# One retention and HGRN layer step over prompt and sample tokens

A Trainium2 kernel in Tile, and a series of changes to it. Each change is traced through the code, then its result is given.

The kernel projects 2048 prompt tokens through split high and low float32r weights and eight sample tokens through split or plain F32 weights, using seven-product block multiplication (`CHAIN`) for most of the prompt's value, query, key and gate matrices. A first loop over `TOK` produces these matrices in `v_pair`, and the `after` lists interleave decode work and the retention recurrence of `r_steps` with the products. A second loop over `order` runs the HGRN projections and recurrences by halves, reusing the SBUF of the closed `vq` and `abp` pools. Matmuls accumulate in PSUM, the vector and scalar engines evacuate it, and intermediate results travel through DRAM tiles such as `o_dram` and `qt_dram`. Tracked dependencies between tile accesses supply all semaphores, and each pool slot passes to a new tile only after every accessor of the old one.

## The inputs

The reference program's inputs, by name, type and shape:

~~~text
x_prompt: float32 [1, 2048, 1024]
x_sample: float32 [8, 1, 1024]
state_ret: float32 [1, 8, 4, 128, 128]
state_hgrn: float32 [1, 8, 4, 128, 128]
norm_g: float32 [1, 1024]
w_in: float32 [1, 1024, 4096]
ret_norm_g: float32 [1, 512]
hg_norm_g: float32 [1, 512]
hg_lb: float32 [2, 512]
w_out: float32 [1, 1024, 1024]
final_norm_g: float32 [1024]
~~~

## The kernel

This version passes the check below. Parts that the changes do not touch are left out, as marked.

~~~python
from contextlib import ExitStack
import numpy as np
import concourse.bass as bass
import concourse.tile as tile
from concourse import mybir
from concourse._compat import with_exitstack
from concourse.masks import make_identity
F32 = mybir.dt.float32
F32R = mybir.dt.float32r
U8 = mybir.dt.uint8
AF = mybir.ActivationFunctionType
ALU = mybir.AluOpType
PSUM = bass.MemoryType.PSUM
DRAM = bass.MemoryType.DRAM
P = 128
D = 1024
KT = D // P
T = 2048
HALF = T // 2
NB = 8
NH = 4
CH = HALF // P
GW = 512
EPS = 1e-6
KSCALE = P ** -0.5
GAMMA = [1.0 - 2.0 ** (-5 - h) for h in range(NH)]
LEVELS = [1, 2, 4, 8, 16, 32, 64]
SMALL = [1, 2, 4, 8, 16]
PACK = dict(gk=4, gkd=4, epsg=4, ng=8, hg_lb=8, id32=32, xs_t=64, lmask=16 * len(SMALL), causal=P)
PACK_AT = {n: sum(list(PACK.values())[:i]) for i, n in enumerate(PACK)}
PACK_W = sum(PACK.values())
AHEAD = 1
RQ, RK, RV, RG, HQ, HF, HI, HG = range(8)
@with_exitstack
def step_kernel(ctx, tc, a, out):
    nc = tc.nc
    pe, act, dve, pool, sp = nc.tensor, nc.scalar, nc.vector, nc.gpsimd, nc.sync
    const = ctx.enter_context(tc.tile_pool(name="const", bufs=1))
    sm = ctx.enter_context(tc.tile_pool(name="sm", bufs=2))
    xp = ctx.enter_context(tc.tile_pool(name="xp", bufs=1))
    wp = ctx.enter_context(tc.tile_pool(name="wp", bufs=3))
    rawp = ctx.enter_context(tc.tile_pool(name="rawp", bufs=6))
    ps_pj = ctx.enter_context(tc.tile_pool(name="ps_pj", bufs=2, space=PSUM))
    ps_lv = ctx.enter_context(tc.tile_pool(name="ps_lv", bufs=2, space=PSUM))
    ps_o = ctx.enter_context(tc.tile_pool(name="ps_o", bufs=2, space=PSUM))
    ps_tr = ctx.enter_context(tc.tile_pool(name="ps_tr", bufs=2, space=PSUM))
    dr = ctx.enter_context(tc.tile_pool(name="dr", bufs=1, space=DRAM))
    o_dram = dr.tile([8, P, T], F32, tag="o_dram", name="o_dram")
    d_dram = dr.tile([8, NB, P], F32, tag="d_dram", name="d_dram")
    vd_dram = dr.tile([2, NB, GW], F32, tag="vd_dram", name="vd_dram")
    vg_dram = [
        [[dr.tile([CH, P, GW], F32, tag=f"{x}{n}{ty}", name=f"{x}{n}{ty}") for ty in range(2)] for n in range(2)]
        for x in ("v_dram", "qg_dram", "kg_dram")
    ]
    qt_dram = dr.tile([2 * CH, P, GW], F32, tag="qt_dram", name="qt_dram")
    dg_dram = dr.tile([8, NB, P], F32, tag="dg_dram", name="dg_dram")
    a_dram = [dr.tile([P, KT, 2 * P], F32, tag=f"a_dram{p}", name=f"a_dram{p}") for p in range(8)]
    s_dram = [dr.tile([2, P, 2, 4, P], F32, tag=f"s_dram{p}", name=f"s_dram{p}") for p in range(8)]
    w_sums_dram = [
        {op: dr.tile([P, 4, GW], F32, tag=f"ws{n}{op}", name=f"ws{n}{op}") for op in ("T1", "T2", "T3", "T4")}
        for n in range(3)
    ]
    ident = const.tile([P, P], F32, name="ident")
    make_identity(nc, ident)
    ones = const.tile([P, P], F32, name="ones")
    pool.memset(ones, 1.0)
    mhalf = const.tile([P, 8], F32, name="mhalf")
    pool.memset(mhalf, -0.5)
    wu = ps_tr.tile([P, P], F32, tag="tr", name="wu")
    for n in range(14):
        pe.matmul(wu, ones, ones, start=True, stop=True)
    zero = const.tile([P, 24], F32, name="zero")
    dve.memset(zero, 0.0)
    warm = const.tile([P, 1], F32, name="warm")
    act.activation(warm, zero[:, 0:1], AF.Sigmoid)
    g_in = const.tile([P, KT], F32, name="g_in")
    sp.dma_start(g_in, a["norm_g"])
    pk = const.tile([P, PACK_W], F32, name="pk")
    def packed(name):
        o = PACK_AT[name]
        return pk[:, o : o + PACK[name]]
# ... lines 82 to 84 left out
    lbd = const.tile([P, NH], F32, name="lbd")
    lb = const.tile([P, NH], F32, name="lb")
    lb1 = const.tile([P, NH], F32, name="lb1")
    lmask = const.tile([P, len(SMALL) * 16], U8, name="lmask")
    rs_all = const.tile([P, T // P], F32, name="rs_all")
    rsd = const.tile([NB, 2], F32, name="rsd")
    const.tile([P, 56], F32, name="fill")
    dq, dk, df = (const.tile([P, 8, NB], F32, name=f"d{n}") for n in "qkf")
    def rsqrt_mean(dst, src, n, eps):
        pool.tensor_scalar(dst, src, 1.0 / n, eps, op0=ALU.mult, op1=ALU.add)
        pool.tensor_tensor(dst, dst, mhalf[: dst.shape[0], : dst.shape[1]], op=ALU.pow)
    def hi_lo(h, l, src):
        act.activation(h, src, AF.Copy)
        dve.tensor_tensor(l, src, h.bitcast(F32), op=ALU.subtract)
    def split(r, name):
        h = wp.tile([P, D], F32R, tag="wh", name=name + "h")
        l = wp.tile([P, D], F32R, tag="wl", name=name + "l")
        hi_lo(h, l, r)
        return h, l
    def behind(f):
# ... lines 105 to 110 left out
        with ExitStack() as es:
            for i in last.values():
                es.enter_context(tc.issue_after(i))
            f()
    order = [(half, h) for half in range(2) for h in range(NH)]
    want = [g * NH + h for half, h in order for g in (HF, HQ)]
    w_ready = []
    w_used = [0]
    def w_load():
        if len(w_ready) < len(want):
            n, j = len(w_ready), want[len(w_ready)]
            r = rawp.tile([P, D], F32, tag="raw", name=f"wr{n}")
            sp.dma_start(r, a["w_in"][j])
            w_ready.append(split(r, f"w{n}_"))
    def w_next(j):
        n = w_used[0]
        assert want[n] == j
        while len(w_ready) <= n:
            w_load()
        w_used[0] += 1
        return w_ready[n]
    x_cur = {}
    x0p = []
    def x_alloc(blk):
        pl = x0p[0] if blk % 2 else xp
        x_cur[blk] = tuple(pl.tile([P, KT, 528], F32R, tag=f"x{t}{1 - blk % 2}", name=f"x{t}{blk}") for t in "hl")
    def x_load(blk, kp):
        r = rawp.tile([P, 2, 512], F32, tag="raw", name=f"xr{blk}{kp}")
        for j in range(2):
            sp.dma_start(
                r[:, :, j * 256 : j * 256 + 256], a_dram[2 * blk + j][:, 2 * kp : 2 * kp + 2]
            )
        return r
    def x_split(blk, kp, r):
        xh, xl = x_cur[blk]
        kk = slice(2 * kp, 2 * kp + 2)
        hi_lo(xh[:, kk, :512], xl[:, kk, :512], r)
    V_ORDER = [4, 5, 6, 7, 2, 3, 0, 1]
    TOK = V_ORDER + [1, 2, 4, 5, 3, 6, 7, 0] + list(range(8))
    N_V = len(V_ORDER)
    vctx = ExitStack()
    vq = vctx.enter_context(tc.tile_pool(name="vq", bufs=1))
    actx = ExitStack()
    abp = actx.enter_context(tc.tile_pool(name="abp", bufs=1, side="right"))
    ablk = [abp.tile([P, 6, 4, P], F32R, tag=f"ab{t}", name=f"ab_{t}") for t in "hl"]
    a21 = [[abp.tile([P, 4, P], F32R, tag=f"z{t}{n}", name=f"a21{t}{n}") for t in "hl"] for n in range(2)]
    side = [xp.tile([P, KT, 528], F32R, tag=f"x{t}1", name=f"wv_{t}") for t in "hl"]
    Bop = {}
    for n, op in enumerate(("B21", "B11")):
        Bop[op] = [
            t.rearrange("p k n -> p (k n)")[:, n * 2048 : n * 2048 + 2048].rearrange("p (k n) -> p k n", k=4)
            for t in side
        ]
    for op in ("T2", "T3", "T1", "B22", "T4"):
        Bop[op] = [vq.tile([P, 4, GW], F32R, tag=op + t, name=op + t) for t in "hl"]
    b12 = [[wp.tile([P, 2, GW], F32R, tag="w" + t, name=f"B12{t}{n}") for n in range(2)] for t in "hl"]
    def wv(op, k):
        if op == "B12":
            return [t[k // 2][:, k % 2] for t in b12]
        return [t[:, k] for t in Bop[op]]
    bank_n = [0]
    def bank(shape, name, at=None):
        if at is not None:
            return ((ps_pj, ps_lv)[at]).tile(shape, F32, tag=("pj", "lv")[at], name=name)
        pl, tag = ((ps_pj, "pj"), (ps_lv, "lv"), (ps_o, "o"), (ps_tr, "tr"))[(0, 1, 2, 0, 1, 2, 3)[bank_n[0] % 7]]
        bank_n[0] += 1
        return pl.tile(shape, F32, tag=tag, name=name)
    xr = {}
    def tok_load(i):
        p = TOK[i]
        xr[i] = [rawp.tile([P, 4, 2 * P], F32, tag="raw", name=f"xr{i}{j}") for j in range(2)]
# ... lines 182 to 184 left out
        if spooled(i):
            sraw[i] = [rawp.tile([P, 2, 4, P], F32, tag="raw", name=f"S{n}_{i}") for n in range(2)]
            for n, r in enumerate(sraw[i]):
                sp.dma_start(r, s_dram[p][n])
    def spooled(i):
        return i >= 2 * N_V or (i >= N_V and TOK[i] not in TOK[:2])
    def same(i):
        return 0 < i < len(TOK) and TOK[i] == TOK[i - 1]
    def slot(i):
        return (i - sum(same(n) for n in range(i + 1))) % 2
    def stats(i):
        p = V_ORDER[i]
        ms = sm.tile([P, 4], F32, tag="ms", name=f"ms{p}")
        for j in range(2):
            c = 2 * p + j
            for h in range(2):
                r = vq.tile([P, GW], F32, tag="xn", name=f"xn{c}{h}", bufs=2)
# ... lines 202 to 207 left out
    def spread_dg(i):
        t = vq.tile([P, GW], F32, tag="rk", name=f"dg{i}")
        dgs[i] = [t[:, :P], t[:, P : 2 * P]]
        for dg, c in zip(dgs[i], (2 * TOK[i], 2 * TOK[i] + 1)):
            dve.tensor_scalar(dg, ident, rs_all[:, c : c + 1], None, op0=ALU.mult)
    def spread(i):
        pt = ps_tr.tile([P, 2, P], F32, tag="tr", name=f"prs{i}")
        for j, dg in enumerate(dgs[i]):
            pe.matmul(pt[:, j], ones, dg, start=True, stop=True)
        dst = vq.tile([P, GW], F32, tag="rq", name=f"rb{i}")[:, :256]
# ... lines 218 to 220 left out
    def tok_ops(i):
# ... lines 222 to 238 left out
        ta, tb = (rawp.tile([P, 2, 4, P], F32, tag="raw", name=f"S{n}_{i}") for n in range(2))
# ... lines 240 to 260 left out
    def v_out(n, c, ty, src):
        half, cc = divmod(c, CH)
        sp.dma_start(vg_dram[n][half][ty][cc], src)
    PRODUCTS = [("A11", "B11"), ("A12", "B21"), ("S2", "T2"), ("S3", "T3"), ("S1", "T1"), ("S4", "B22"), ("A22", "T4")]
# ... lines 265 to 269 left out
    CHAIN = [("A11", "B11", "a"), ("A12", "B21", "b"), ("S2", "T2", "a"), ("S1", "T1", "c"),
             ("S3", "T3", "a"), ("S4", "B22", "c"), ("A22", "T4", "a")]
    def turn(dst, src, cs, name):
        x = src.rearrange("p (h two d) -> p h two d", two=2, d=64)
        y = dst.rearrange("p (h two d) -> p h two d", two=2, d=64)
        t1, t2 = (vq.tile([P, GW], F32, tag="xn", name=f"t{n}{name}", bufs=2) for n in range(2))
# ... lines 276 to 287 left out
    def rot_load(i):
        rot[i] = vq.tile([P, 2, P], F32, tag="rot", name=f"rot{i}")
        sp.dma_start(rot[i], a["rot"][TOK[i]])
    rot = {}
    def v_pair(i, after):
# ... lines 293 to 295 left out
        def keep(tag, ps):
            box[tag] = vq.tile([P, GW], F32, tag="u2" if tag == "u2" else "s1", name=f"{tag}_{i}")
            act.activation(box[tag], ps, AF.Copy)
        def emit(c, ty, ps, plus):
            key = n_set == 2 and ty == 0
            if key:
                pl, tag = (abp, "zh0") if c % 2 else (vq, "rk")
                o = pl.tile([P, GW], F32, tag=tag, name=f"rk{c}")
                rk[c] = o
            else:
                o = vq.tile([P, GW], F32, tag="vo", name=f"vo{i}{c}{ty}", bufs=3)
# ... lines 307 to 320 left out
            if n_set == 1 and ty == 0:
                q_wait.append((c, o))
            elif not key:
                v_out(n_set, c, ty, o)
# ... lines 325 to 351 left out
    def q_flip():
        c, o = q_wait.pop()
        pt = ps_tr.tile([P, 4, P], F32, tag="tr", name=f"pqt{c}")
        for h in range(NH):
            pe.transpose(pt[:, h], o[:, h * P : (h + 1) * P], ident)
        t = vq.tile([P, GW], F32, tag="vo", name=f"qt{c}", bufs=3)
# ... lines 358 to 360 left out
    def tok_load0(i, k0):
        tag = {0: "s1", 4: "u2", 2: "rv", 6: "vo"}[k0]
        r = vq.tile([P, GW], F32, tag=tag, name=f"x0r{i}{k0}", bufs=3 if tag == "vo" else 1)
        x0r[i, k0] = r.rearrange("p (k t) -> p k t", k=2)
        sp.dma_start(x0r[i, k0], a["x_t"][V_ORDER[i], :, k0 : k0 + 2])
# ... lines 366 to 377 left out
    def wv_load(k, cuts=1):
        pl, tag = {3: (wp, "wh"), 7: (wp, "wl")}.get(k, (rawp, "raw"))
        wr[k] = pl.tile([P, 2, GW], F32, tag=tag, name=f"wvr{k}")
# ... lines 381 to 386 left out
    def wv_split(k):
        for ty in range(2):
            h, l = wv(f"B{k // 4 + 1}{ty + 1}", k % 4)
            hi_lo(h, l, wr[k][:, ty])
# ... lines 391 to 396 left out
    def wv_comb(k):
        for op, r in w_sums(wr[k], wr[k + 4]):
            h, l = wv(op, k)
            hi_lo(h, l, r)
    def wg_load(n, k):
        for kk in (k, k + 4):
            wr[kk] = rawp.tile([P, 2, GW], F32, tag="raw", name=f"wgr{n}{kk}")
            sp.dma_start(wr[kk].rearrange("p g n -> p (g n)"), a[f"w_{n}"][kk])
    pgd = {}
    def wg_decode(n, k):
        if n not in pgd:
            pgd[n] = ps_o.tile([P, 256], F32, tag="o", name=f"pgd{n}")
        for kk in (k, k + 4):
            four(pgd[n], xs[:, kk], wr[kk].rearrange("p a b -> p (a b)"), kk == 0, kk == KT - 1)
    def wg_spool(n, k):
        for op, r in w_sums(wr[k], wr[k + 4]):
            sp.dma_start(w_sums_dram[n][op][:, k], r)
    def wg_decode_out(n):
        t, u = (vq.tile([NB, GW], F32, tag="vo", name=f"gd{n}{ty}", bufs=3) for ty in range(2))
        for ty, x in enumerate((t, u)):
            for m in range(2):
                j = 2 * ty + m
                act.activation(x[:, m * 256 : m * 256 + 256], pgd[n][32 * j : 32 * j + NB], AF.Copy)
        sg = vq.tile([NB, GW], F32, tag="rg", name=f"gds{n}")
        act.activation(sg, u, AF.Sigmoid)
        dve.tensor_tensor(u, u, sg, op=ALU.mult)
        hd = NH * (n - 1)
        sp.dma_start(dg_dram[hd : hd + NH].rearrange("u b d -> b u d"), u.rearrange("b (u d) -> b u d", d=P))
        r = vq.tile([NB, GW], F32, tag="rv", name=f"gdr{n}")
        rotd = vq.tile([NB, GW], F32, tag="rk", name=f"rotd{n}")[:, :P]
        sp.dma_start(rotd, a["rotd"])
        turn(r, t, rotd, f"d{n}")
        dec_rot[n] = r
    dec_rot = {}
    def wg_decode_turn(n):
        pt = ps_tr.tile([P, NH, NB], F32, tag="tr", name=f"pdr{n}")
        for h in range(NH):
            pe.transpose(pt[:, h], dec_rot[n][:, h * P : (h + 1) * P], ident[:NB, :NB])
        act.activation((None, dq, dk)[n][:, :NH], pt, AF.Copy)
    wg_raw = {}
    def wg_fetch(m, op):
        wg_raw[op] = []
        g_sums = w_sums_dram[m]
        if op not in g_sums:
            k0, c0 = 4 * (int(op[1]) - 1), GW * (int(op[2]) - 1)
        for n in range(2):
            if op in g_sums:
                kk = slice(2 * n, 2 * n + 2)
                r = Bop[op][1][:, kk].bitcast(F32)
                pool.dma_start(r, g_sums[op][:, kk])
            else:
                r = rawp.tile([P, 2, GW], F32, tag="raw", name=f"wg{m}{op}{n}")
                kk = slice(k0 + 2 * n, k0 + 2 * n + 2)
                sp.dma_start(r, a[f"w_{m}"][kk, :, c0 : c0 + GW].rearrange("k p n -> p k n"))
            wg_raw[op].append(r)
# ... lines 452 to 456 left out
    def decode_inputs():
        msd = sm.tile([NB, 2], F32, tag="msd", name="msd")
        for h in range(2):
            r = vq.tile([NB, GW], F32, tag="xn", name=f"xns{h}", bufs=2)
# ... lines 461 to 465 left out
    def four(ps, x, w, first, last):
        for j in range(4):
            pe.matmul(ps[32 * j : 32 * j + x.shape[1]], x, w[:, j * 256 : j * 256 + 256], start=first, stop=last)
    pvd = []
    def decode_values(k):
        if not pvd:
            pvd.append(bank([P, 256], "pvd"))
        four(pvd[0], xs[:, k], wr[k].rearrange("p a b -> p (a b)"), k == 0, k == KT - 1)
    def decode_values_out():
        for ty in range(2):
            t = vq.tile([NB, GW], F32, tag="vo", name=f"vd{ty}", bufs=3)
            for n in range(2):
                j = 2 * ty + n
                act.activation(t[:, n * 256 : n * 256 + 256], pvd[0][32 * j : 32 * j + NB], AF.Copy)
            dve.tensor_scalar(t, t, rsd[:, ty : ty + 1], None, op0=ALU.mult)
            sp.dma_start(vd_dram[ty], t)
    dgd = vq.tile([NB, NB], F32, tag="dgd", name="dgd")
    def decode_dg():
        dve.tensor_scalar(dgd, ident[:NB, :NB], rsd[:, 1:2], None, op0=ALU.mult)
    def decode_spread():
        pt = ps_tr.tile([P, NB], F32, tag="tr", name="prsd")
        pe.matmul(pt, ones[:NB, :], dgd, start=True, stop=True)
        rb = vq.tile([P, NB], F32, tag="rbd", name="rbd")
        act.activation(rb, pt, AF.Copy)
        dve.tensor_tensor(xs, xs, rb.unsqueeze(1).to_broadcast([P, KT, NB]), op=ALU.mult)
    def x_decode():
        xh1, xl1 = x_cur[1]
        hi_lo(xh1[:, :, 512:520], xl1[:, :, 512:520], xs)
    def plain_out(i, c, ty, ps):
        cc = 2 * V_ORDER[i] + c
        o = vq.tile([P, GW], F32, tag="vo", name=f"vp{cc}{ty}", bufs=3)
        act.activation(o, ps, AF.Copy, scale=rs_all[:, cc : cc + 1])
        v_out(0, cc, ty, o)
    def plain_k(i, ps, c, ty, k, first, last):
        three(ps, av(i, f"A{c + 1}{k // 4 + 1}", k % 4), wv(f"B{k // 4 + 1}{ty + 1}", k % 4), first, last)
# ... lines 501 to 572 left out
    def r_begin():
        for x, tag in (("kT", "zl0"), ("rA", "zh1"), ("rS", "zl1")):
            zz[x] = abp.tile([P, GW], F32, tag=tag, name=x)
    heads = [slice(h * P, (h + 1) * P) for h in range(NH)]
    def r_load(c, x):
        rb_of[c, x] = vq.tile([P, GW], F32, tag="r" + x, name=f"r{x}{c}")
        src = qt_dram[c] if x == "q" else vg_dram["vg".index(x)][c // CH]["vg".index(x)][c % CH]
        sp.dma_start(rb_of[c, x], src)
    def r_flip(c):
        pt = ps_tr.tile([P, 4, P], F32, tag="tr", name=f"pkt{c}")
        for h, cc in enumerate(heads):
            pe.transpose(pt[:, h], rk[c][:, cc], ident)
        act.activation(zz["kT"], pt.rearrange("p a b -> p (a b)"), AF.Copy)
        for h, cc in enumerate(heads):
            act.activation(rk[c][:, cc], rk[c][:, cc], AF.Copy, scale=gkd[:, h : h + 1])
    def r_score(c):
        pa = ps_o.tile([P, 4, P], F32, tag="o", name=f"par{c}")
        for h, cc in enumerate(heads):
            pe.matmul(pa[:, h], zz["kT"][:, cc], rb_of[c, "q"][:, cc], start=True, stop=True)
        for h, cc in enumerate(heads):
            dve.scalar_tensor_tensor(zz["rA"][:, cc], pa[:, h], gk[:, h : h + 1], causal, op0=ALU.mult, op1=ALU.mult)
    def r_update(c):
        pu = ps_o.tile([P, 4, P], F32, tag="o", name=f"pur{c}")
        for h, cc in enumerate(heads):
            pe.matmul(pu[:, h], rk[c][:, cc], rb_of[c, "v"][:, cc], start=True, stop=True)
        rb_of[c, "u"] = pu
    def r_out(c):
        po = ps_o.tile([P, 4, P], F32, tag="o", name=f"por{c}")
        for h, cc in enumerate(heads):
            pe.matmul(po[:, h], zz["rA"][:, cc], rb_of[c, "v"][:, cc], start=True, stop=c == 0)
            if c:
                pe.matmul(po[:, h], rb_of[c, "q"][:, cc], zz["rS"][:, cc], start=False, stop=True)
        pu = rb_of[c, "u"]
        for h, cc in enumerate(heads):
            if c:
                dve.scalar_tensor_tensor(zz["rS"][:, cc], zz["rS"][:, cc], GAMMA[h] ** P, pu[:, h], op0=ALU.mult, op1=ALU.add)
            else:
                dve.tensor_copy(zz["rS"][:, cc], pu[:, h])
        o = vq.tile([P, GW], F32, tag="vo", name=f"obr{c}", bufs=3)
        ms = sm.tile([P, 4], F32, tag="oms", name=f"omr{c}")
        for h, cc in enumerate(heads):
            act.activation(o[:, cc], po[:, h], AF.Square, scale=P ** -0.5, accum_out=ms[:, h : h + 1])
        pool.tensor_tensor(ms, ms, epsg, op=ALU.add)
        pool.tensor_tensor(ms, ms, mhalf[:, :4], op=ALU.pow)
        for h, cc in enumerate(heads):
            dve.scalar_tensor_tensor(
                o[:, cc], po[:, h], ms[:, h : h + 1], rb_of[c, "g"][:, cc], op0=ALU.mult, op1=ALU.mult
            )
        rb_of[c, "o"] = o
    def r_turn(c):
        o = rb_of[c, "o"]
        pt = ps_tr.tile([P, 4, P], F32, tag="tr", name=f"potr{c}")
        for h, cc in enumerate(heads):
            pe.transpose(pt[:, h], o[:, cc], ident)
        for h, cc in enumerate(heads):
            act.activation(o[:, cc], pt[:, h], AF.Copy, scale=ng[:, h : h + 1])
        pool.dma_start(
            o_dram[:NH, :, c * P : (c + 1) * P].rearrange("h d t -> d h t"), o.rearrange("p (h t) -> p h t", t=P)
        )
    def r_last():
        sf = vq.tile([P, GW], F32, tag="vo", name="sf", bufs=3)
        for h, cc in enumerate(heads):
            dve.tensor_scalar(sf[:, cc], zz["rS"][:, cc], 1.0 / GAMMA[h], None, op0=ALU.mult)
        pool.dma_start(
            out["new_ret_prompt"][0, 0].rearrange("h d v -> d h v"), sf.rearrange("p (h v) -> p h v", v=P)
        )
    def r_steps(p):
        ca, cb = 2 * p, 2 * p - 1
        cb = min(cb, 2 * N_V - 1)
        at = {}
        def put(n, *f):
            at.setdefault(n, []).extend(f)
        if p:
            put(0, lambda: r_load(cb, "g"))
            put(0.5, lambda: r_flip(cb))
            put(1.5, lambda: r_score(cb), lambda: r_update(cb))
            put(2.5, lambda: r_out(cb))
            put(4.5, lambda: r_turn(cb))
        if p:
            put(0.5, lambda: r_turn(ca - 2))
        if p < N_V:
            late = 0 if p else 0.5
            put(2.5, lambda: r_load(ca, "q"), lambda: r_load(ca, "v"))
            put(3 + late, lambda: r_flip(ca))
            put(4, lambda: r_load(ca, "g"))
            put(4.5, lambda: r_score(ca), lambda: r_update(ca))
            put(5.5, lambda: r_out(ca), lambda: r_load(ca + 1, "q"), lambda: r_load(ca + 1, "v"))
        return at
    n_tok = len(TOK)
    SPLIT_AT = 3
    for i in range(2, n_tok):
        after = {n: [] for n in range(7)}
        m, j = i // N_V + 1, i % N_V
        if N_V <= i < 2 * N_V:
            after[2.5] = [q_flip]
        if N_V < i <= 2 * N_V:
            after.setdefault(0.5 if i < 2 * N_V else 2, []).append(q_flip)
        if i in (N_V, 2 * N_V):
            after[4 if i == N_V else 1] += [lambda m=i // N_V: wg_decode_turn(m)]
        if i == 2 * N_V:
            r_begin()
        if i >= 2 * N_V:
            for n, f in r_steps(i - 2 * N_V).items():
                after.setdefault(n, []).extend(f)
        if same(i + 1):
            for op in ("S1", "S2", "S3", "S4"):
# ... lines 679 to 693 left out
        if i + 2 < N_V:
            after[2] += [lambda i=i: stats(i + 2)]
        if N_V <= i + 1 < n_tok:
            after[6] += [lambda i=i: rot_load(i + 1)]
        if i == 2:
            after[3] += [decode_dg]
            after[5] += [decode_spread]
        if m < 3:
# ... lines 702 to 704 left out
            if j == 7:
                after[0] += [lambda m=m: wg_decode_out(m)]
                for n, (_, op, _) in enumerate(CHAIN):
                    after[n] = [lambda m=m, op=op: wg_fetch(m, op)] + after[n]
        if i >= N_V - 1 and j in (7, 0) and i < n_tok - 1:
            for n, (_, op, _) in enumerate(CHAIN):
                if (n + SPLIT_AT) // 7 == (j + 1) % N_V:
                    after[(n + SPLIT_AT) % 7] += [lambda op=op: behind(lambda: wg_split(op))]
        if i == n_tok - 1:
# ... lines 714 to 722 left out
    def scan_pools():
        vctx.close()
        pools["ep"] = ectx.enter_context(tc.tile_pool(name="ep", bufs=1, side="right"))
        pools["tp"] = ctx.enter_context(tc.tile_pool(name="tp", bufs=4))
        pools["vp"] = ctx.enter_context(tc.tile_pool(name="vp", bufs=12))
        up = pools["up"] = rctx.enter_context(tc.tile_pool(name="up", bufs=1))
        pools["A"] = up.tile([P, CH, P], F32, tag="Ah", name="Ah")
        dve.memset(pools["A"], 0.0)
        pools["S"] = [up.tile([P, P], F32, tag=f"S{u}", name=f"S{u}") for u in range(NH)]
    SEGS = {
# ... lines 733 to 735 left out
    def seg_steps(w, half, seg, name, evac):
        t0, n, blk, b0 = seg
        box = {}
        def step(part):
            if part == 0:
                box["ps"] = ps_pj.tile([P, n], F32, tag="pj", name=f"pj{name}_{t0}")
# ... lines 742 to 753 left out
    def w_load_ahead():
        while len(w_ready) < min(w_used[0] + AHEAD, len(want)):
            w_load()
    def sub_steps(half, j, name, evac, seg_list=None):
        box = []
        def w():
            if not box:
                box.append(w_next(j))
            return box[0]
        return [seg_steps(w, half, seg, name, evac) for seg in SEGS[half]]
    def values(n, half, ty, h, g):
        v = pools["vp"].tile([P, 4, P], F32, tag="v", name=f"v{n}{half}{ty}{h}{g}")
        sp.dma_start(v, vg_dram[n][half][ty][4 * g : 4 * g + 4, :, h * P : (h + 1) * P].rearrange("c t d -> t c d"))
        return v
    def hgrn_proj(half, h):
        name = f"h{half}{h}"
        u = {}
        def alloc():
            if not u:
                for x, n, b in (("f", HALF + NB, 1), ("k", HALF + NB, 2), ("q", HALF + NB, 1), ("qt", HALF, 2)):
                    u[x] = pools["ep"].tile([P, n], F32, tag=f"u{x}", name=f"{x}{name}", bufs=b)
            return u
        def evac_f(t0, n, ps):
            f, k = alloc()["f"], u["k"]
            tt = slice(t0, t0 + n)
            xr = pools["tp"].tile([P, 512], F32, tag="tmp", name=f"fx{name}{t0}")
            sg = pools["tp"].tile([P, 512], F32, tag="tmp", name=f"fs{name}{t0}")
            act.activation(sg[:, :n], ps, AF.Sigmoid)
            act.activation(xr[:, :n], ps, AF.Sigmoid, scale=-1.0)
            dve.tensor_scalar(
                f[:, tt], sg[:, :n], lb1[:, h : h + 1], lb[:, h : h + 1], op0=ALU.mult, op1=ALU.add
            )
            dve.tensor_scalar(k[:, tt], xr[:, :n], lb1[:, h : h + 1], None, op0=ALU.mult)
        def evac_q(t0, n, ps):
            f, q, qt = (alloc()[x] for x in ("f", "q", "qt"))
            tt = slice(t0, t0 + n)
            sg = pools["tp"].tile([P, 512], F32, tag="tmp", name=f"qs{name}{t0}")
            act.activation(sg[:, :n], ps, AF.Sigmoid)
            dve.tensor_tensor(q[:, tt], ps, sg[:, :n], op=ALU.mult)
            m = min(t0 + n, HALF)
            dve.tensor_tensor(qt[:, t0:m], q[:, t0:m], f[:, t0:m], op=ALU.mult)
        steps = [
            sub_steps(half, HF * NH + h, "f" + name, evac_f),
            sub_steps(half, HQ * NH + h, "q" + name, evac_q),
        ]
        return u, steps
    def tail_steps(half, hd, acol, qcol, vcol, kT, decay, old, eps, gcol, name, ksb, ns):
        st = pools["up"].tile([P, ns, P], F32, tag=f"st{ns}", name=f"st{name}")
        ob = {}
        def kt(g):
            pt = ps_tr.tile([P, 4, P], F32, tag="tr", name=f"pk{name}{g}")
# ... lines 805 to 807 left out
            ksb[g] = pools["tp"].tile([P, 4, P], F32, tag="ks", name=f"ks{name}{g}", bufs=2)
            act.activation(ksb[g], pt, AF.Copy)
        def uu(g):
            pu = ps_lv.tile([P, 4, P], F32, tag="lv", name=f"pu{name}{g}")
# ... lines 812 to 821 left out
        def oo(g):
            po = ps_o.tile([P, 4, P], F32, tag="o", name=f"po{name}{g}")
# ... lines 824 to 829 left out
            ms = sm.tile([P, 4], F32, tag="oms", name=f"oms{name}{g}")
            for j in range(4):
                jk = pools["tp"].tile([P, P], F32, tag="jk", name=f"jk{name}{g}{j}", bufs=1)
                act.activation(jk, po[:, j], AF.Square, accum_out=ms[:, j : j + 1])
            rs = sm.tile([P, 4], F32, tag="ors", name=f"ors{name}{g}")
            rsqrt_mean(rs, ms, P, eps)
            ob[g] = pools["tp"].tile([P, 4, P], F32, tag="ob", name=f"ob{name}{g}", bufs=2)
# ... lines 837 to 840 left out
        def tr(g):
            pt = ps_tr.tile([P, 4, P], F32, tag="tr", name=f"pot{name}{g}")
            for j in range(4):
                pe.transpose(pt[:, j], ob[g][:, j], ident)
            ot = pools["tp"].tile([P, 512], F32, tag="ot", name=f"ot{name}{g}", bufs=2)
# ... lines 846 to 849 left out
        return dict(k0=lambda: kt(0), k1=lambda: kt(1), u0=lambda: uu(0), u1=lambda: uu(1),
                    o0=lambda: oo(0), o1=lambda: oo(1), t0=lambda: tr(0), t1=lambda: tr(1))
    def joined(*fs):
        def run():
            for f in fs:
                f()
        return run
    def keep_state(half, hd, name):
        if half == 0:
            return None
        old = sm.tile([P, P], F32, tag="old", name=f"old{name}", bufs=1)
        dve.tensor_copy(old, pools["S"][hd - NH])
        return old
    def hgrn_rec(half, h, u):
# ... lines 864 to 866 left out
        A = pools["A"]
        box = {}
        vcol, gcol = (lambda c, n=n: box[n, c // 4][:, c % 4] for n in "vg")
        def load():
            for g in range(2):
                box["v", g], box["g", g] = values(0, half, 1, h, g), values(2, half, 1, h, g)
# ... lines 873 to 882 left out
        def products():
            box["fp"] = pools["ep"].tile([P, HALF], F32, tag="fp", name=f"fp{name}")
# ... lines 885 to 887 left out
        def update(li):
            b = LEVELS[li]
            qv, kv = views(b)
            nb = HALF // (2 * b)
            two = spans(li).rearrange("p (n two) -> p n two", two=2)
            dve.tensor_tensor(
                kv[:, :, 0, :], kv[:, :, 0, :], two[:, :, 1:2].to_broadcast([P, nb, b]), op=ALU.mult
            )
            dve.tensor_tensor(
                qv[:, :, 1, :], qv[:, :, 1, :], two[:, :, 0:1].to_broadcast([P, nb, b]), op=ALU.mult
            )
        def keep(li):
            b = LEVELS[li]
            ss = pools["ep"].tile([P, 3 * 512], F32, tag="kept", name=f"kept{name}{li}")
# ... lines 902 to 906 left out
            update(li)
        def small(dst, li, ss=None):
            b = LEVELS[li]
            m = 32 // (2 * b)
            for c in range(CH):
                for i in range(4):
# ... lines 913 to 920 left out
                    pe.matmul(dst[32 * i : 32 * i + 32, c], kk, qq, start=True, stop=True)
        def put(src, li):
            b = LEVELS[li]
            m = 32 // (2 * b)
            mk = lmask[:, li * 16 : (li + 1) * 16].rearrange("p (n b) -> p n b", b=b)
            dve.copy_predicated(
                box["Ab"].rearrange("p c (n two b) -> p c n two b", two=2, b=b)[:, :, :, 1, :],
                mk.unsqueeze(1).to_broadcast([P, CH, m, b]),
                src.rearrange("p c (n b) -> p c n b", b=b),
            )
        def scores0():
            box["Ab"] = pools["up"].tile([P, CH, 32], F32, tag="Ab", name=f"Ab{name}")
            pa = ps_lv.tile([P, 2, CH, 32], F32, tag="lv", name=f"pa{name}")
# ... lines 934 to 946 left out
        def scores(li):
            pl = ps_lv.tile([P, 2, CH, 16], F32, tag="lv", name=f"pl{name}{li}")
            small(pl[:, 0], li, box["kept"])
            small(pl[:, 1], li + 1)
            update(li + 1)
            put(pl[:, 0], li)
            put(pl[:, 1], li + 1)
            keep(li + 2)
        def scores3():
            p5 = ps_lv.tile([P, CH, 32], F32, tag="lv", name=f"pl{name}5")
            p6 = ps_lv.tile([64, CH, 64], F32, tag="lv", name=f"pl{name}6")
# ... lines 958 to 971 left out
            for i in (0, 64):
                act.activation(A[i : i + 32, :, i + 32 : i + 64], p5[i : i + 32], AF.Copy)
            act.activation(A[0:64, :, 64:128], p6, AF.Copy)
            for i in range(4):
                pp = slice(32 * i, 32 * i + 32)
                act.activation(A[pp, :, pp], box["Ab"][pp], AF.Copy)
        old = keep_state(half, hd, name)
        t = tail_steps(
# ... lines 980 to 982 left out
        def last():
            if half == 1:
                pool.dma_start(out["new_hgrn_prompt"][0, 0, h], pools["S"][hd - NH])
        steps = [(0, scores0), (2.3, lambda: scores(1)), (0, load), (2.3, lambda: scores(3)), (2.3, scores3)]
        steps += [(1.9, t["k0"]), (0.9, joined(t["u0"], t["k1"])), (1.1, t["u1"]),
                  (1.2, t["o0"]), (0.6, t["o1"]), (1.4, t["t0"]), (0.6, t["t1"]), (0, last)]
        if half == 0:
            steps.insert(0, (0, lambda: collect(h, u)))
        return steps
    def collect(h, u):
        for dst, key in ((dq, "q"), (dk, "k"), (df, "f")):
            dve.tensor_copy(dst[:, NH + h], u[key][:, HALF:])
    t_dram = {
        (x, n): dr.tile([P, 2, 4, GW], F32, tag=f"t{x}{n}", name=f"t_dram{x}{n}") for x in "hl" for n in range(2)
    }
    traw = {}
    def t_load_raw(k):
        traw[k] = [rawp.tile([P, 2, GW], F32, tag="raw", name=f"wot{k}{n}") for n in range(3)]
# ... lines 1001 to 1014 left out
    def t_spool(k, n):
        ra, rb, t = traw[k]
        for x, y in zip("hl", split((t, ra)[n].rearrange("p a b -> p (a b)"), f"wos{k}{n}")):
            pool.dma_start(t_dram[x, n][:, :, k], y.bitcast(F32).rearrange("p (a b) -> p a b", a=2))
    dec = {}
    def d_load(hd):
        ty, h = divmod(hd, NH)
        S = rawp.tile([P, NB, P], F32, tag="raw", name=f"dS{hd}")
        vb = rawp.tile([P, NB, P], F32, tag="raw", name=f"dv{hd}")
# ... lines 1024 to 1035 left out
    def d_add(hd):
# ... lines 1037 to 1042 left out
        if hd == 0:
            dec["q"] = pools["up"].tile([P, 8, 32], F32, tag="dqp", name="dqp")
            dve.tensor_copy(dec["q"][:, :, 8:32], zero.unsqueeze(1).to_broadcast([P, 8, 24]))
            dve.tensor_copy(dec["q"][:, :, 0:8], dq)
    def d_mm(hd):
# ... lines 1048 to 1050 left out
        e = pools["tp"].tile([P, 512], F32, tag="tmp", name=f"de{hd}")
        pt = ps_o.tile([P, 256], F32, tag="o", name=f"pd{hd}")
        four(pt, dec["q"][:, hd], S.rearrange("p b d -> p (b d)"), True, True)
        act.activation(e[:, :256], pt, AF.Copy)
        for i in range(2):
            act.dma_start(d_dram[hd, i::2], e[i : i + 103 : 34, i * P : i * P + P])
    def d_norm():
        x = sm.tile([8 * NB, P], F32, tag="old", name="do", bufs=1)
        pool.dma_start(x, d_dram.rearrange("u b d -> (u b) d"))
        g = sm.tile([8 * NB, P], F32, tag="dgt", name="dgt", bufs=1)
        pool.dma_start(g, dg_dram.rearrange("u b d -> (u b) d"))
        dec["o"], dec["g"] = x, g
    def d_ms():
        x = dec["o"]
        ms = sm.tile([8 * NB, 1], F32, tag="dms", name="dms")
        jk = sm.tile([8 * NB, P], F32, tag="sf", name="dsq", bufs=1)
        act.activation(jk, x, AF.Square, accum_out=ms)
        rsqrt_mean(ms, ms, P, EPS)
        dec["ms"] = ms
    def d_rs():
        dve.scalar_tensor_tensor(dec["o"], dec["o"], dec["ms"], dec["g"], op0=ALU.mult, op1=ALU.mult)
    def d_tr():
        pt = ps_tr.tile([P, 8 * NB], F32, tag="tr", name="pdt")
# ... lines 1074 to 1078 left out
    def wd_load(k):
        wd[k] = rawp.tile([P, D], F32, tag="raw", name=f"wd{k}")
# ... lines 1081 to 1083 left out
    def wd_mm(k):
        if k == 0:
            wd["ps"] = ps_tr.tile([P, 256], F32, tag="tr", name="pyd")
        four(wd["ps"], dq[:, k], wd[k], k == 0, k == KT - 1)
    def wd_out():
        y, ms = dec["y"], sm.tile([P, 2], F32, tag="yms", name="ymsd")[:NB]
        for i in range(2):
            cc = slice(i * GW, i * GW + GW)
            t = pools["tp"].tile([P, GW], F32, tag="tmp", name=f"yd{i}")[:NB]
# ... lines 1093 to 1112 left out
    def side_steps(i):
        return [(at - i, f) for at, f in side_at if i <= at < i + 1]
    def place(steps, extra):
        out_, extra = [], list(extra)
        for n, s in enumerate(steps):
# ... lines 1118 to 1120 left out
        return out_ + [(0, s) for _, s in extra]
    def merge(fill, rec, span=0.98):
        total, due = sum(w for w, _ in fill), sum(w for w, _ in rec)
        at, n, need = 0.0, 0, 0.0
# ... lines 1125 to 1131 left out
        for _, s in rec[n:]:
            s()
    def weave(steps, extra, lo=0.0, hi=1.0):
        out_, n = [], 0
        for i, s in enumerate(steps):
# ... lines 1137 to 1158 left out
    SEG_MAJOR = (0, 3, 4, 7)
    def x_steps(blk):
        if blk == 1:
            return [lambda kp=kp: x_split(1, kp, x_raw[1, kp]) for kp in range(4)] + [x_decode]
        raw = {}
        def load(kp):
            raw[kp] = x_load(blk, kp)
        def part(kp):
            behind(lambda: x_split(blk, kp, raw[kp]))
            if kp + 1 < 4:
                load(kp + 1)
        return [lambda: (x_alloc(blk), load(0))] + [lambda kp=kp: part(kp) for kp in range(4)]
    wo = []
    def wo_steps(i):
        def alloc():
            pl = x0p[0] if i else xp
            wo.append(tuple(pl.tile([P, 4, D], F32R, tag=f"x{t}{1 - i}", name=f"wo{t}{i}") for t in "hl"))
        def part(j):
            oh, ol = wo[i]
            k = 4 * i + j
            r = rawp.tile([P, D], F32, tag="raw", name=f"wor{k}")
# ... lines 1180 to 1191 left out
    rec = []
    tail = r_steps(N_V)
    tail_f = [lambda n=n: [f() for f in tail[n]] for n in sorted(tail)]
    for i in range(len(order)):
        fill, u = unit(i)
        fill = place(fill, [(at, lambda f=f: behind(f)) for at, f in side_steps(i)])
        if i == 0:
            head = [n for n, (w, f) in enumerate(fill) if w][:8]
            early = [fill[n][1] for n in head]
            fill = [x for n, x in enumerate(fill) if n not in head]
            x_raw.update({(1, kp): x_load(1, kp) for kp in range(4)})
            for n, f in enumerate(early):
                f()
                if n in (0, 2, 4, 6, 7):
                    tail_f.pop(0)()
            r_last()
            actx.close()
            x0p.append(ctx.enter_context(tc.tile_pool(name="x0p", bufs=1, side="right")))
            x_alloc(1)
            scan_pools()
        merge(fill, rec)
        rec = hgrn_rec(*order[i], u)
    fg = pools["tp"].tile([P, D], F32, tag="fg", name="fg", bufs=1)
# ... lines 1215 to 1217 left out
    def topv(op, k):
        if op in ("T1", "T2"):
            return [t[k] for t in (t1 if op == "T1" else t2)]
        return [t[:, k] for t in Top[op]]
    def t_load(n, pair):
        for x, t in zip("hl", Top[n]):
            pool.dma_start(t, t_dram[x, pair[0]][:, pair[1]])
    def t2_load():
        for x in "hl":
            t2.append([pools["vp"].tile([P, GW], F32R, tag="v", name=f"oT2{x}{n}") for n in range(4)])
            for n in range(4):
                pool.dma_start(t2[-1][n], t_dram[x, 0][:, 0, n])
    def y_load(x_src, n, name):
        y = rawp.tile([P, D], F32, tag="raw", name=f"y{name}")
        sp.dma_start(y[:n], x_src)
        return y
    def finish_y(ps, y, dst, n, name, junk):
        ms = sm.tile([P, 2], F32, tag="yms", name=f"yms{name}")
# ... lines 1236 to 1244 left out
    def junk():
        junks[0] += 1
        return pools["tp"].tile([P, 512], F32, tag="tmp", name=f"yj{junks[0]}")
    oc = {}
    def o_load(c):
        r = rawp.tile([P, 8, P], F32, tag="raw", name=f"or{c}")
        sp.dma_start(r, o_dram[:, :, c * P : (c + 1) * P].rearrange("h p t -> p h t"))
        oc[c] = split(r.rearrange("p h t -> p (h t)"), f"oc{c}_")
    def out_steps(c):
        box = {}
        def part(kh, i, s):
            if (kh, i, s) == pairs[0] + (0,):
# ... lines 1257 to 1260 left out
                box["ps"] = [
                    ps_pj.tile([P, 512], F32, tag="pj", name=f"py{c}{n}") for n in range(2)
# ... lines 1263 to 1282 left out
    PLAIN = 2
    oraw, osum, oop = {}, {}, {}
    def op_load(i):
        oraw[i] = [rawp.tile([P, 8, P], F32, tag="raw", name=f"or{c}") for c in (2 * i, 2 * i + 1)]
        for c, r in zip((2 * i, 2 * i + 1), oraw[i]):
            sp.dma_start(r, o_dram[:, :, c * P : (c + 1) * P].rearrange("h p t -> p h t"))
    def op_views(i):
        ra, rb = oraw[i]
        return ra[:, 0:4], ra[:, 4:8], rb[:, 0:4], rb[:, 4:8]
# ... lines 1292 to 1297 left out
    def op_s12(i):
        a11, a12, a21, a22 = op_views(i)
        ta, tb = (rawp.tile([P, 2, 4, P], F32, tag="raw", name=f"oS{n}_{i}") for n in range(2))
# ... lines 1301 to 1308 left out
    def op_pair(i, src, n0, n1, pl=None):
# ... lines 1310 to 1312 left out
        else:
            h, l = (pl.tile([P, D], F32R, tag="q" + t, name=f"op{i}{n0}{t}", bufs=2) for t in "hl")
# ... lines 1315 to 1317 left out
    def op_a(i):
        op_pair(i, oraw[i][0], "A11", "A12")
    def op_s23(i):
        op_pair(i, osum[i][0], "S2", "S3")
    def op_s14(i):
        op_pair(i, osum[i][1], "S1", "S4", op)
    def op_a22(i):
        h, l = (pools["tp"].tile([P, GW], F32R, tag=t, name=f"op{i}A22{t}", bufs=2) for t in ("ks", "ob"))
        hi_lo(h, l, op_views(i)[3].rearrange("p a b -> p (a b)"))
        oop[i, "A22"] = (h, l)
    xro = {}
    def xr_load(i):
        for c in (2 * i, 2 * i + 1):
            xro[c] = op.tile([P, D], F32, tag="xro", name=f"xro{c}", bufs=3)
            sp.dma_start(xro[c], a["x_prompt"][0, c * P : (c + 1) * P, :])
    def y_sq(c, col, ms):
        jk = pools["tp"].tile([P, GW], F32, tag="tmp", name=f"yj{c}{col}")
        act.activation(jk, xro[c][:, col], AF.Square, accum_out=ms)
# ... lines 1336 to 1345 left out
    def o_pair(i, after):
# ... lines 1347 to 1350 left out
        ms = {c: sm.tile([P, 2], F32, tag="yms", name=f"yms{c}") for c in (ca, cb)}
        def keep(key):
            box[key] = pools["tp"].tile([P, GW], F32, tag="tmp", name=f"o{key}_{i}")
            return box[key]
# ... lines 1355 to 1414 left out
    oe = ctx.enter_context(tc.tile_pool(name="oe", bufs=1, side="right"))
    for x in "hl":
        t1.append([
            pools["vp"].tile([P, GW], F32R, tag="v", name=f"oT1{x}{n}") if x == "h"
            else oe.tile([P, GW], F32R, tag=f"T1{x}{n}", name=f"oT1{x}{n}") for n in range(4)
# ... lines 1420 to 1422 left out
    op = ctx.enter_context(tc.tile_pool(name="op", bufs=1))
    Top["T3"] = [op.tile([P, 4, GW], F32R, tag="T3" + t, name="oT3" + t) for t in "hl"]
# ... lines 1425 to 1454 left out
_OUTS = {
# ... lines 1456 to 1512 left out
def kernel(**inputs):
# ... lines 1514 to 1517 left out
    a = {
        k: nc.dram_tensor(f"in_{k}", v.shape, mybir.dt.from_np(v.dtype), kind="ExternalInput").ap()
# ... lines 1520 to 1522 left out
    for k, shape in _OUTS.items():
        sh = (NB, D) if k == "y_sample" else shape
        o[k] = nc.dram_tensor(f"out_{k}", sh, F32, kind="ExternalOutput").ap()
# ... lines 1526 to 1531 left out
~~~

## The check

Each version is built for the chip and then run in the instruction-level simulator with its race detector on. The run must end, and the outputs must be finite and agree with the reference within bounds. A version can fail by a data race (a PSUM bank conflict among them), a semaphore race, a deadlock, NaN or inf, wrong values, a read of memory that it has not written, or a refusal by the build. The simulator fills memory that was never written with NaN and refuses most reads of bytes that still belong to an earlier tile. Tile gives a tile its slot at its first write; tiles of one tag take their slots in the order in which the code first writes them, while other ready work may be reordered; a deadlock over slots is found when the kernel is built.

## Change 1, to the kernel above

~~~diff
--- before.py
+++ after.py
@@ -114,20 +114,32 @@
             f()
     order = [(half, h) for half in range(2) for h in range(NH)]
     want = [g * NH + h for half, h in order for g in (HF, HQ)]
-    w_ready = []
+    w_ready, w_stores = [], []
+    w_kept = [dr.tile([2 * NH, P, D], F32, tag=f"w_kept{t}", name=f"w_kept{t}") for t in "hl"]
     w_used = [0]
     def w_load():
         if len(w_ready) < len(want):
             n, j = len(w_ready), want[len(w_ready)]
+            if n >= 2 * NH:
+                hl = tuple(wp.tile([P, D], F32R, tag="w" + t, name=f"w{n}_{t}") for t in "hl")
+                for t, x in zip(hl, w_kept):
+                    sp.dma_start(t.bitcast(F32), x[n - 2 * NH])
+                w_ready.append(hl)
+                return
             r = rawp.tile([P, D], F32, tag="raw", name=f"wr{n}")
             sp.dma_start(r, a["w_in"][j])
             w_ready.append(split(r, f"w{n}_"))
+            for t, x in zip(w_ready[-1], w_kept):
+                w_stores.append((x[n], t))
     def w_next(j):
         n = w_used[0]
         assert want[n] == j
         while len(w_ready) <= n:
             w_load()
         w_used[0] += 1
+        while w_stores:
+            dst, t = w_stores.pop(0)
+            pool.dma_start(dst, t.bitcast(F32))
         return w_ready[n]
     x_cur = {}
     x0p = []
@@ -150,6 +162,7 @@
     N_V = len(V_ORDER)
     vctx = ExitStack()
     vq = vctx.enter_context(tc.tile_pool(name="vq", bufs=1))
+    vt = vctx.enter_context(tc.tile_pool(name="vt", bufs=1))
     actx = ExitStack()
     abp = actx.enter_context(tc.tile_pool(name="abp", bufs=1, side="right"))
     ablk = [abp.tile([P, 6, 4, P], F32R, tag=f"ab{t}", name=f"ab_{t}") for t in "hl"]
@@ -162,7 +175,7 @@
             for t in side
         ]
     for op in ("T2", "T3", "T1", "B22", "T4"):
-        Bop[op] = [vq.tile([P, 4, GW], F32R, tag=op + t, name=op + t) for t in "hl"]
+        Bop[op] = [vt.tile([P, 4, GW], F32R, tag=op + t, name=op + t) for t in "hl"]
     b12 = [[wp.tile([P, 2, GW], F32R, tag="w" + t, name=f"B12{t}{n}") for n in range(2)] for t in "hl"]
     def wv(op, k):
         if op == "B12":
@@ -644,16 +657,15 @@
             at.setdefault(n, []).extend(f)
         if p:
             put(0, lambda: r_load(cb, "g"))
-            put(0.5, lambda: r_flip(cb))
-            put(1.5, lambda: r_score(cb), lambda: r_update(cb))
-            put(2.5, lambda: r_out(cb))
-            put(4.5, lambda: r_turn(cb))
+            put(1, lambda: r_flip(cb))
+            put(2, lambda: r_score(cb), lambda: r_update(cb))
+            put(3, lambda: r_out(cb))
+            put(5, lambda: r_turn(cb))
         if p:
             put(0.5, lambda: r_turn(ca - 2))
         if p < N_V:
-            late = 0 if p else 0.5
-            put(2.5, lambda: r_load(ca, "q"), lambda: r_load(ca, "v"))
-            put(3 + late, lambda: r_flip(ca))
+            put(3, lambda: r_load(ca, "q"), lambda: r_load(ca, "v"))
+            put(3.5, lambda: r_flip(ca))
             put(4, lambda: r_load(ca, "g"))
             put(4.5, lambda: r_score(ca), lambda: r_update(ca))
             put(5.5, lambda: r_out(ca), lambda: r_load(ca + 1, "q"), lambda: r_load(ca + 1, "v"))
@@ -983,8 +995,8 @@
         def last():
             if half == 1:
                 pool.dma_start(out["new_hgrn_prompt"][0, 0, h], pools["S"][hd - NH])
-        steps = [(0, scores0), (2.3, lambda: scores(1)), (0, load), (2.3, lambda: scores(3)), (2.3, scores3)]
-        steps += [(1.9, t["k0"]), (0.9, joined(t["u0"], t["k1"])), (1.1, t["u1"]),
+        steps = [(1.0, scores0), (2.3, lambda: scores(1)), (0, load), (2.3, lambda: scores(3)), (2.3, scores3)]
+        steps += [(1.9, t["k0"]), (0.3, t["k1"]), (0.9, t["u0"]), (0.8, t["u1"]),
                   (1.2, t["o0"]), (0.6, t["o1"]), (1.4, t["t0"]), (0.6, t["t1"]), (0, last)]
         if half == 0:
             steps.insert(0, (0, lambda: collect(h, u)))
@@ -1202,7 +1214,7 @@
             x_raw.update({(1, kp): x_load(1, kp) for kp in range(4)})
             for n, f in enumerate(early):
                 f()
-                if n in (0, 2, 4, 6, 7):
+                if n in (0, 1, 2, 4, 6, 7):
                     tail_f.pop(0)()
             r_last()
             actx.close()
~~~

The change stores the first half's split weights to `w_kept` for reloading, moves operand tiles into `vt`, and re-times steps in `r_steps`, `hgrn_rec` and the `tail_f` loop. Two things are to be checked: whether each `w_kept` entry is stored from its intact `wh` or `wl` tile before `w_load` reads it, and whether every entry of `tail_f` runs before `r_last`.

`order` runs by halves, so `want[n]` equals `want[n - 8]`, and `x[n - 2 * NH]` names the right matrix. For n < 8 `w_load` queues `(x[n], t)` for both tiles, and `w_next` issues the stores before returning the pair. Each store thus stands in the code ahead of the matmuls reading the same tile, and the slot is released only after both; `bitcast(F32)` moves the bits unchanged. Loading entry 8 requires `w_used` to be 8, when eight `w_next` calls have issued all sixteen stores. The Trainium skill's page "DMA: Bandwidth & Descriptors" orders a load behind a store only by the completion semaphore; `w_kept` is a tracked DRAM tile, so the load waits on it.

`r_steps(N_V)` has cb = 15 and skips the `p < N_V` block. Its keys are 0 (`g` load), 0.5 (`r_turn(14)`), 1 (flip), 2 (score and update), 3 (`r_out`) and 5 (`r_turn(15)`): six entries. The early loop pops at 0, 1, 2, 4, 6 and 7, six times in sorted order, and `r_last()` follows with `tail_f` empty. Within a pair, `r_out(cb)` is listed at 3 ahead of the `q` and `v` loads of `ca`, and running `t["k1"]` before `t["u0"]` keeps two `ks` tiles alive, for which that tag has `bufs=2`.

Verdict: it passes the check.

Result: the version passed the check.

## Change 2, on top of change 1

~~~diff
--- before.py
+++ after.py
@@ -735,8 +735,8 @@
     def scan_pools():
         vctx.close()
         pools["ep"] = ectx.enter_context(tc.tile_pool(name="ep", bufs=1, side="right"))
+        pools["vp"] = ctx.enter_context(tc.tile_pool(name="vp", bufs=12))
         pools["tp"] = ctx.enter_context(tc.tile_pool(name="tp", bufs=4))
-        pools["vp"] = ctx.enter_context(tc.tile_pool(name="vp", bufs=12))
         up = pools["up"] = rctx.enter_context(tc.tile_pool(name="up", bufs=1))
         pools["A"] = up.tile([P, CH, P], F32, tag="Ah", name="Ah")
         dve.memset(pools["A"], 0.0)
@@ -792,10 +792,8 @@
             sg = pools["tp"].tile([P, 512], F32, tag="tmp", name=f"fs{name}{t0}")
             act.activation(sg[:, :n], ps, AF.Sigmoid)
             act.activation(xr[:, :n], ps, AF.Sigmoid, scale=-1.0)
-            dve.tensor_scalar(
-                f[:, tt], sg[:, :n], lb1[:, h : h + 1], lb[:, h : h + 1], op0=ALU.mult, op1=ALU.add
-            )
-            dve.tensor_scalar(k[:, tt], xr[:, :n], lb1[:, h : h + 1], None, op0=ALU.mult)
+            act.activation(f[:, tt], sg[:, :n], AF.Identity, scale=lb1[:, h : h + 1], bias=lb[:, h : h + 1])
+            act.activation(k[:, tt], xr[:, :n], AF.Copy, scale=lb1[:, h : h + 1])
         def evac_q(t0, n, ps):
             f, q, qt = (alloc()[x] for x in ("f", "q", "qt"))
             tt = slice(t0, t0 + n)
~~~

The change opens pool `vp` before `tp` in `scan_pools` and computes `f` and `k` in `evac_f` with scalar-engine activations instead of vector-engine operations. Two things are to be checked: whether the `Identity` and `Copy` activations apply `lb1` and `lb` per partition as before, and whether `vp` and `tp` tiles at their new addresses wait for the last use of the `vq` and `vt` bytes beneath.

`evac_f` used to compute `f` as `sg * lb1 + lb` and `k` as `xr * lb1`, with column h of `lb1` and `lb` as per-partition scalars. The new lines pass the same `[P, 1]` columns as `scale` and `bias`. The Trainium skill's page "ScalarE: Activation LUTs" gives `func(scale * in + bias)` with per-partition pointer operands, applied as one fused multiply-add. `Identity` yields `lb1 * sg + lb` and `Copy` yields `lb1 * xr`, the same values up to rounding. The reads of `sg` and `xr` behind the two `Sigmoid` writes are tracked dependencies, on one engine too.

`vp` holds 12 slots of 2048 bytes, and exchanging it with `tp` leaves their sum unchanged while each moves to other bytes. The `vt` operands and the `vq` tiles of the retention tail are used in the `TOK` loop, in the `tail_f` entries and in `r_last()`, whose `sf` tile a DMA reads. All of these stand before `scan_pools()` and its `vctx.close()`. The release of such a tile depends on all its accessors, that DMA included, and a first write into a `vp` or `tp` slot over its bytes waits for the release.

Verdict: it passes the check.

Result: the version passed the check.

## Change 3, to the kernel above

~~~diff
--- before.py
+++ after.py
@@ -644,16 +644,15 @@
             at.setdefault(n, []).extend(f)
         if p:
             put(0, lambda: r_load(cb, "g"))
-            put(0.5, lambda: r_flip(cb))
-            put(1.5, lambda: r_score(cb), lambda: r_update(cb))
-            put(2.5, lambda: r_out(cb))
-            put(4.5, lambda: r_turn(cb))
+            put(1, lambda: r_flip(cb))
+            put(2, lambda: r_score(cb), lambda: r_update(cb))
+            put(3, lambda: r_out(cb))
+            put(5, lambda: r_turn(cb))
         if p:
             put(0.5, lambda: r_turn(ca - 2))
         if p < N_V:
-            late = 0 if p else 0.5
-            put(2.5, lambda: r_load(ca, "q"), lambda: r_load(ca, "v"))
-            put(3 + late, lambda: r_flip(ca))
+            put(3, lambda: r_load(ca, "q"), lambda: r_load(ca, "v"))
+            put(3.5, lambda: r_flip(ca))
             put(4, lambda: r_load(ca, "g"))
             put(4.5, lambda: r_score(ca), lambda: r_update(ca))
             put(5.5, lambda: r_out(ca), lambda: r_load(ca + 1, "q"), lambda: r_load(ca + 1, "v"))
~~~

The change re-times the retention steps in `r_steps`, moving most of chunk `cb`'s steps half a slot later and the loads and flip of chunk `ca` to 3 and 3.5. Two things are to be checked: whether `r_out(cb)` reads its `rq` and `rv` tiles before `r_load(ca, ...)` replaces them, and whether every entry of `tail_f` built from `r_steps(N_V)` is called.

At key 3 of pair p `put` has listed `r_out(cb)` ahead of `r_load(ca, "q")` and `r_load(ca, "v")`. The tags `rq` and `rv` have one slot each, filled for `cb` at 5.5 of the previous pair. The matmuls of `r_out(cb)` therefore stand before the loads in the code, and the slots pass on only when those readers are done. The first place holds.

`r_steps(N_V)` has ca = 16 and cb = 15 and skips the `p < N_V` block. Its keys are now 0 (`g` load), 0.5 (`r_turn(14)`), 1 (`r_flip(15)`), 2 (score and update), 3 (`r_out(15)`) and 5 (`r_turn(15)`). The flip no longer shares 0.5 with `r_turn(14)`, so `tail_f` has six entries. The loop pops at n in (0, 2, 4, 6, 7), five times, and `r_last()` follows with `r_turn(15)` uncalled.

That call alone stores `rb_of[15, "o"]` to `o_dram[:NH, :, 1920:2048]`. The output phase loads these columns for all eight heads, and four heads were never written: NaN here, leftover DRAM bytes on a chip.

Verdict: it produces NaN or inf.

Result: the version produced NaN or inf.

~~~text
NonfiniteError: o_dram_86 has 65536 nan elements, 50%
~~~
